# A change to a kernel

A Trainium2 kernel in raw Bass. Each change is traced through the code before it is run; then its result is given, and at the end why.

## The inputs

From the reference program:

~~~python
D_MODEL = 1024
BATCH = 1
SEQ = 512
DEPTH = 1
CHUNK = 64
Q_BLOCK = 128
ROPE_THETA = 10000.0
EPS = 1e-6
GN_EPS = 1e-5
NEG_BIG = -1e30
A_HEADS = 8
A_HEAD_DIM = 64
IDX_HEADS = 8
IDX_DIM = 64
TOPK_MAX = 256
A_WIDTH = A_HEADS * A_HEAD_DIM
R_HEADS = 4
R_QK_DIM = 128
R_V_DIM = 256
R_WIDTH = R_HEADS * R_V_DIM
D_FF = 2816
PLE_DIM = 256
IN_SPLITS = (
    A_HEADS * A_HEAD_DIM,
    A_HEAD_DIM,
    A_HEAD_DIM,
    IDX_HEADS * IDX_DIM,
    IDX_DIM,
    IDX_HEADS,
    R_HEADS * R_QK_DIM,
    R_HEADS * R_QK_DIM,
    R_HEADS * R_V_DIM,
    R_HEADS * R_V_DIM,
    D_MODEL,
    D_MODEL,
)
IN_WIDTH = sum(IN_SPLITS)
N_MIXERS = 4
NORM_EPS = 1e-6
GLA_HEADS = 4
GLA_DK = D_MODEL // 2
GLA_DV = D_MODEL
GLA_RANK = 16
GLA_TAU = 16.0
GLA_CHUNK = 64
GLA_IN = 2 * GLA_DK + 2 * GLA_DV + GLA_RANK
RWKV_HEAD = 64
RWKV_HEADS = D_MODEL // RWKV_HEAD
RWKV_DECAY_RANK = 64
RWKV_A_RANK = 64
RWKV_GATE_RANK = 128
RWKV_GN_EPS = 64e-5
RWKV_SHIFT_MIXES = 6
SB_HEADS = 16
def setup_inputs(seed=0):
    out = dict(first_inputs(seed))
    for name, value in second_inputs(seed + 1).items():
        if name != "x":
            out[name + "_2"] = value
    return out
def setup_inputs(seed=0):
    import zlib
    import numpy as np
    out = dict(_drawn_inputs(seed))
    spreads = {}
    factors = {'ffn1_norm': 3.48,
     'ret_gn': 4.979,
     'ffn2_norm': 3.613,
     'ple_norm': 31.231,
     'l0_gla_out_norm_2': 5.097,
     'l0_norm2_2': 4.155,
     'l0_ffn_conv_b_2': 4.284,
     'final_norm_2': 8.376}
    for name, (base, spread) in spreads.items():
        noise = np.random.default_rng([zlib.crc32(name.encode()), seed]).standard_normal(out[name].shape)
        drawn = base * np.exp(spread * noise) if base else spread * noise
        out[name] = jnp.asarray(drawn.astype(out[name].dtype))
    for name, factor in factors.items():
        out[name] = (out[name] * factor).astype(out[name].dtype)
    return out
~~~

## The kernel

This version passes the check below. Parts that the changes do not touch are left out, as marked.

~~~python
from contextlib import ExitStack
import numpy as np
import concourse.bass as bass
from concourse import mybir
F32 = mybir.dt.float32
F32R = mybir.dt.float32r
I32 = mybir.dt.int32
ALU = mybir.AluOpType
ACT = mybir.ActivationFunctionType
AX_X = mybir.AxisListType.X
P = 128
S = 512
NT = S // P
D = 1024
KD = D // P
FF = 2816
KF = FF // P
CHUNK = 64
TOPK = min(256, S // 4)
TOPK_STEPS = 8
A_HEADS, A_DIM = 8, 64
# ... lines 22 to 31 left out
TAKEN = -3.0e38
RING = 4
# ... lines 34 to 36 left out
SPREAD_AT = (3, 6)
BANKS = 4
POOL_OUT = (0, 1)
HALF = S // 2
# ... lines 41 to 48 stand in the diff
PRODUCTS = ("g1", "s2", "g2", "s3", "s1", "s4", "u2")
TWO_PI = 2.0 * np.pi
PI_A = 6.28125
PI_B = float(np.float32(np.floor((TWO_PI - PI_A) * 2 ** 21) / 2 ** 21))
PI_C = float(np.float32(TWO_PI - PI_A - PI_B))
PI_MAX = 3.1415925
VECTORS = [("ffn1_norm", KD), ("mix_norm", KD), ("ret_gn", KD), ("ffn2_norm", KD), ("ple_norm", KD),
           ("final_norm", KD), ("l0_norm1", KD), ("gla_out_norm", KD), ("l0_norm2", KD), ("final_norm_2", KD),
           ("b_alpha", 4), ("conv_w0", 2 * KF), ("conv_w1", 2 * KF), ("conv_w2", 2 * KF), ("conv_b", 2 * KF)]
COL = {name: sum(n for _, n in VECTORS[:i]) for i, (name, _) in enumerate(VECTORS)}
NCOLS = sum(n for _, n in VECTORS)
C_ID, C_MASK, C_INV_A, C_INV_R, C_SGN_A, C_SGN_R, NCONST = 0, P, P + CHUNK, P + CHUNK + 1, P + CHUNK + 2, P + CHUNK + 3, P + CHUNK + 4
MIX = [("rg", 0, 0), ("kk",), ("iq", 0), ("to", 2, "iq", 1), ("rot", "kk"), ("rot", "iq", 0), ("iq", 1), ("to", 2, "iq", 2),
       ("rot", "iq", 1), ("iq", 2), ("to", 4, "iq", 3), ("rot", "iq", 2), ("iq", 3), ("to", 1, "rq", 0), ("rot", "iq", 3),
       ("rq", 0), ("to", 2, "rg", 0, 1), ("rot", "rq", 0), ("rg", 0, 1), ("rk", 0), ("to", 5, "rva", 0), ("rot", "rk", 0),
       ("rva", 0), ("to", 5, "rq", 1), ("index", 3, 0), ("to", 6, "rq", 1), ("rscore", 0, 0), ("rq", 1), ("rscore", 0, 1),
# ... lines 65 to 120 left out
class Plan:
# ... lines 122 to 125 left out
        self.first = {}
    def up(self, name):
        self.first[name] = (self.slabs, self.tiles)
# ... lines 129 to 133 left out
    def down(self, name):
        self.first[name] = (self.slabs, self.tiles)
# ... lines 136 to 145 left out
        self.first[name] = (self.slabs, self.tiles)
# ... lines 147 to 154 left out
def layer_program(nc, A, out):
# ... lines 156 to 166 left out
    with ExitStack() as ctx:
        def sb(name, shape, dt=F32, on=ctx, side="left"):
            return on.enter_context(nc.sbuf_tensor(name, shape, dt, side=side))
        def sem(name):
            return ctx.enter_context(nc.semaphore(name))
# ... lines 172 to 175 left out
        with ExitStack() as spot:
            hid_raw = sb("hid_raw", [P, LATE, S], F32, spot)
# ... lines 178 to 182 left out
        rstd = sb("rstd", [P, S])
# ... lines 184 to 189 left out
        gate_t, up_t, sq = tmp[:, 0:2, :], tmp[:, 2:4, :], tmp[:, 4:6, :]
# ... lines 191 to 204 left out
        with ExitStack() as region:
# ... lines 206 to 209 left out
            with ExitStack() as inner:
                comb_raw = sb("comb_raw", [P, len(PRODUCTS), QUART, 2, HALF], F32, inner)
# ... lines 212 to 261 left out
        acc = ctx.enter_context(nc.psum_tensor("acc", [P, BANKS, S], F32))
# ... lines 263 to 275 left out
        hi_ready = sem("hi_ready")
        lo_ready = sem("lo_ready")
        slab_used = sem("slab_used")
        half_hi = sem("half_hi")
        half_lo = sem("half_lo")
        sum_made = sem("sum_made")
        sum_hi = sem("sum_hi")
        sum_lo = sem("sum_lo")
# ... lines 284 to 289 stand in the diff
        comb_lo = sem("comb_lo")
        tile_done = sem("tile_done")
        tile_freed = sem("tile_freed")
# ... lines 293 to 310 left out
        prod_ready = sem("prod_ready")
# ... lines 312 to 400 left out
        TABLES = [(C_INV_A, 0.25, cos_a, None), (C_INV_A, 0.0, sin_a, C_SGN_A),
# ... lines 402 to 424 left out
        PAIRS = KF - PLAIN
        COMBS = ("g1", "s1", "s2", "s3", "g2", "s4", "u2")
        def hid(f, k):
            if f == 2:
                return hid_hi[:, k, :], hid_lo[:, k, :]
            if k < EARLY:
                return early_hi[:, k, :], early_lo[:, k, :]
            return late_hi[:, k - EARLY, :], late_lo[:, k - EARLY, :]
        def unit(name, of):
            at = PRODUCTS.index(of)
            return (plan.first[name][0] + at // 2) % RING, slice(at % 2 * UNIT, (at % 2 + 1) * UNIT)
        def raw_unit(name, p, of):
            slot = (plan.first[name][0] + 2 * (p % 2) + (of[0] == "u")) % RING
            return w_raw[:, slot, (int(of[1]) - 1) * UNIT:int(of[1]) * UNIT]
# ... lines 439 to 445 stand in the diff
            return 4 * pair_no(f, p) + ("s2", "s3", "s1", "s4").index(of) + 1
        def part_count(f, p, i):
            return 3 * pair_no(f, p) + i
        def comb_count(f, of):
            return len(COMBS) * f + COMBS.index(of) + 1
        def freed_by(f, name, p, of):
            t0 = plan.first[name][1]
            if p == PLAIN:
                return tile_done, t0 + 2 * PLAIN - RING + PRODUCTS.index(of) // 2 + 1
            if of in ("s4", "u2"):
                return tile_done, t0 + 2 * (p - 1) + ("s4", "u2").index(of) + 1
            return q_done, q_count(f, p - 1, of)
        def bank_of(name, p, part):
            return (plan.first[name][1] + (p % 2 if part == "a" else {"b": 2, "c": 3}[part])) % BANKS
        part_1, part_2, part_3 = sq[:, 0, 0:HALF], sq[:, 0, HALF:S], sq[:, 1, 0:HALF]
        block = ctx.enter_context(nc.Block())
        @block.sync
        def _(sp):
# ... lines 464 to 473 left out
            def load_pairs(f, name, w):
                n0 = plan.first[name][0]
                for p in range(PLAIN, KF):
                    if p >= PLAIN + 2:
                        sp.wait_ge(sum_made, made_count(f, p - 2, "s4"))
                    load(n0 + 2 * p, w[2 * p])
                    load(n0 + 2 * p + 1, w[2 * p + 1])
            def load_first_down(f, name, w):
                n0 = plan.first[name][0]
                for j in range(4 * DOWN_SLABS):
                    if j in (0, 2):
                        sp.wait_ge(sum_made, made_count(f, KF - 2 + j // 2, "s4"))
# ... lines 486 to 524 left out
            for step in MIX:
                n, t = plan.first[step]
                load_mix(n + 6)
                if step[0] in ROPE:
                    z = nth(rope_steps, step)
                    half = 64 if step[0] in ("rq", "rk") else 32
                    sp.wait_ge(tile_freed, t + 1)
                    for g in range(P // half):
                        to, of = g * half, (g ^ 1) * half
                        sp.dma_start(up_t[to:to + half, z % 2, :], gate_t[of:of + half, z % 2, :]).then_inc(swapped[z % 2], 16)
# ... lines 535 to 575 left out
        def _(pool):
# ... lines 577 to 579 left out
            def lo_part(slot, width, count):
                pool.wait_ge(hi_ready, count)
                for at in range(0, width, SLAB // 2):
                    part = slice(at, min(at + SLAB // 2, width))
                    ins = pool.tensor_tensor(w_lo[:, slot, part], w_raw[:, slot, part], w_hi[:, slot, part].bitcast(F32), ALU.subtract)
# ... lines 585 to 600 left out
            def lo_pairs(f, name):
                n0 = plan.first[name][0]
                for p in range(PLAIN, KF):
# ... lines 604 to 609 left out
                    lo_unit(name, p, "g2").then_inc(lo_ready, 1)
                pool.wait_ge(hi_ready, n0 + 2 * KF)
                lo_unit(name, KF - 1, "u2").then_inc(lo_ready, 1)
# ... lines 613 to 630 left out
            for p in range(KD // 2):
                pool.wait_ge(hi_ready, p + 1)
                for two in (slice(0, RING // 2), slice(RING // 2, RING)):
                    ins = pool.tensor_tensor(w_lo[:, two, piece(p)], w_raw[:, two, piece(p)], w_hi[:, two, piece(p)].bitcast(F32), ALU.subtract)
                ins.then_inc(lo_ready, 1)
# ... lines 636 to 639 left out
            for step in MIX:
# ... lines 641 to 644 left out
                if step[0] in ("rv", "rva"):
                    for i in range(2):
                        pool.wait_ge(mean_ready, 2 * step[1] + i + 1)
                        part, mean = rv[:, step[1] % 2, 2 * i:2 * i + 2, :], v_mean[:, 4 * (step[1] % 2) + 2 * i:4 * (step[1] % 2) + 2 * i + 2]
                        pool.tensor_tensor(part, part, mean.unsqueeze(2).to_broadcast([P, 2, R_V]), ALU.add).then_inc(rv_ready, 1)
                if step[0] == "rlo":
                    for half in range(2):
                        pool.wait_ge(split_hi, nth(split_steps, (step, half)) + 1)
                        c = 2 * step[1] + half
                        pool.tensor_tensor(yr_lo[:, c, :], y_sq[:, half, :], yr_hi[:, c, :].bitcast(F32), ALU.subtract).then_inc(yr_ready, 1)
# ... lines 655 to 666 left out
            for c in POOL_OUT:
                pool.tensor_tensor(h[:, c, HALF:S], h[:, c, HALF:S], rstd[:, HALF:S], ALU.mult).then_inc(out_pool, 1)
        @block.scalar
        def _(act):
            done = [0]
            def hi_part(slot, width, count, used):
# ... lines 673 to 675 left out
                act.activation(w_hi[:, slot, 0:width], w_raw[:, slot, 0:width], ACT.Copy).then_inc(hi_ready, 1)
            def split_slabs(upto):
                while done[0] < min(upto, N):
                    n = done[0]
                    used = None
                    if n >= RING:
                        kind, count = plan.release[n - RING]
                        used = (tile_done if kind == "tile" else slab_used, count)
                    hi_part(n % RING, plan.width[n], load_count(n), used)
                    done[0] += 1
            def norm_chunk(k, c, gain, tile=None):
                if tile is not None:
                    act.wait_ge(tile_freed, tile + 1)
                if gain is not None:
                    act.activation(u_hi[:, c, :], h[:, c, :], ACT.Copy, scale=gain).then_inc(u_hi_ready, 1)
# ... lines 691 to 693 left out
                act.activation(square(k, e), h[:, c, :], ACT.Square).then_inc(sq_ready, 1)
            def root_tok(stat):
                act.wait_ge(stat_done, stat)
                act.activation(tok_root[:, 0:NT], aux[:, 0, 0:NT], ACT.Sqrt, bias=eps[:, 0:1], scale=1.0 / D).then_inc(root_ready, 1)
# ... lines 698 to 720 stand in the diff
                    if of[0] == "s":
                        act.wait_ge(sum_made, made_count(f, p, {"s1": "s2", "s2": "s4", "s3": "s3", "s4": "s4"}[of]))
                        src = aux[:, int(of[1]) - 1, :]
                    else:
                        n = n0 + 2 * p + (of[0] == "u")
                        act.wait_ge(raw_loaded[n % RING], load_count(n))
                        src = raw_unit(name, p, of)
                    act.activation(w_hi[:, slot, part], src, ACT.Copy).then_inc(then, 1)
                def split_comb(of):
                    q = PRODUCTS.index(of)
                    act.wait_ge(comb_made, comb_count(f, of))
                    act.activation(comb[:, q, :, 0, :], comb_raw[:, q, :, 1, :], ACT.Copy).then_inc(comb_hi, 1)
                def copy_part(p, i):
                    count = q_count(f, p, ("g1", "s2", "s1")[i - 1])
                    act.wait_ge(q_done, count)
                    act.activation((part_1, part_2, part_3)[i - 1], acc[:, bank_of(name, p, "a"), 0:HALF], ACT.Copy).then_inc(part_copied, 1)
                def right_gate(p):
                    act.wait_ge(tile_done, t0 + 2 * p + 1)
                    act.activation(gate_t[:, p % 2, HALF:S], acc[:, bank_of(name, p, "a"), 0:HALF], ACT.Silu).then_inc(gate_act, 1)
# ... lines 740 to 742 left out
                def period(p):
                    more = p + 1 < KF
                    if p > PLAIN:
                        copy_part(p - 1, 3)
                    unit_hi(p, "s1", sum_hi)
                    copy_part(p, 1)
                    if more:
                        unit_hi(p + 1, "g1", half_hi)
                    if p > PLAIN:
                        right_gate(p - 1)
                    unit_hi(p, "s4", sum_hi)
                    unit_hi(p, "u2", hi_ready)
                    if p > PLAIN:
                        act.wait_ge(tile_freed, t0 + 2 * p)
                    copy_part(p, 2)
# ... lines 758 to 795 stand in the diff
                def conv_col(vector, i2, p, part):
                    return cols[:, bass.ds(i2 + (COL[vector] + part * KF + p), 1)]
                def last_tap(part, dst, i2, p):
                    act.wait_ge(tile_freed, i2 * 2 + (t0 + 2 * p + part + 1))
                    act.activation(dst, (z_gate, z_up)[part][:, 2:2 + S], ACT.Identity, scale=conv_col("conv_w2", i2, p, part),
                                   bias=conv_col("conv_b", i2, p, part)).then_inc(conv_tap, 1)
                def hidden_hi(i2, p):
                    act.wait_ge(prod_ready, i2 + (f * KF + p + 1))
                    act.activation(hid_hi[:, i2 + p, :], conv_v, ACT.Copy).then_inc(prod_hi, 1)
# ... lines 805 to 807 left out
                def pair(i2, p, split_a, split_b, first=False):
                    last_tap(0, y_gate[p % 2], i2, p)
                    split_a()
# ... lines 811 to 817 left out
                with act.Fori(0, rounds) as i:
                    for p in (1, 2):
                        def ahead(j):
# ... lines 821 to 826 left out
            def last_squares(part, tile):
                tok = slice(part * HALF, (part + 1) * HALF)
                act.wait_ge(tile_freed, tile + part + 1)
                act.wait_ge(sq_added, SQ[7] - 2)
                act.activation(sq[:, 1, tok], h[:, KD - 1, tok], ACT.Square).then_inc(sq_ready, 1)
            def ffn_down(name, k, gain):
                n0, t0 = plan.first[name]
                for m in range(KD):
                    if m < KD - 1:
                        split_slabs(n0 + DOWN_SLABS * (m + 1) + RING)
                    if name == "down3" and m == KD - 1:
                        act.wait_ge(sq_ready, SQ[6] + len(POOL_OUT))
                        for c in POOL_OUT:
                            act.activation(h[:, c, :], h[:, c, :], ACT.Copy, scale=col("final_norm_2", c)).then_inc(gained, 1)
# ... lines 841 to 844 left out
                    if name == "down2" and m == KD - 1:
                        split_slabs(plan.first["ple"][0] + 2)
                        act.wait_ge(ple_loaded, 16)
                        for c in range(2):
                            act.activation(p_hi[:, c, :], p_raw[:, c, :], ACT.Copy).then_inc(p_split, 1)
                            act.activation(aux[:, 2 + c, :], p_raw[:, c, :], ACT.Copy).then_inc(plain_copied, 1)
# ... lines 851 to 854 left out
            def table(i):
                dst, scale = TABLES[i][2:]
                act.wait_ge(angle_ready, i + 1)
                act.activation(dst, gate_t[:, 1, :], ACT.Sin, scale=1.0 if scale is None else consts[:, scale:scale + 1]).then_inc(table_ready, 1)
            def split_to_hi(step, half, dst, src):
                act.wait_ge(split_in, nth(made_steps, (step, half)) + 1)
                act.activation(dst, src, ACT.Copy).then_inc(split_hi, 1)
            def col(name, c):
                return cols[:, COL[name] + c:COL[name] + c + 1]
            act.wait_ge(consts_set, 2)
            act.activation(small[:, 4:5], eps[:, 0:1], ACT.Sqrt)
            for p in range(KD // 2):
                act.wait_ge(piece_loaded[p], 16)
                act.activation(w_hi[:, 0:RING, piece(p)], w_raw[:, 0:RING, piece(p)], ACT.Copy).then_inc(hi_ready, 1)
                if p == 0:
                    act.wait_ge(vec_loaded, 16)
                for c in (2 * p, 2 * p + 1):
                    act.wait_ge(x_loaded[c], 16)
                    act.activation(u_hi[:, c, :], h[:, c, :], ACT.Copy, scale=col("ffn1_norm", c)).then_inc(u_hi_ready, 1)
                for c in ((), (0, 1), (2, 3), (4, 5, 6, 7))[p]:
                    norm_chunk(0, c, None)
# ... lines 876 to 882 stand in the diff
            root_tok(2)
            for step in MIX:
                kind = step[0]
                n, t = plan.first[step]
                if kind in GATES:
                    split_slabs(n + PROJECTS[kind][0] + RING)
# ... lines 889 to 892 left out
                elif kind == "gate":
                    buf = up_t[:, 0 if step[1] == "ga" else 1, :]
                    act.wait_ge(tile_freed, plan.first[step[1:]][1] + 1)
                    act.activation(buf, buf, ACT.Sigmoid).then_inc(gate_act, 1)
                elif kind == "index":
                    nk = (step[1] + 1) * P
                    for hd in range(2 * step[2], 2 * step[2] + 2):
# ... lines 900 to 903 left out
                        act.activation(sq[:, j % 2, 0:nk], aux[:, pair_bank(step[2], hd), 0:nk], ACT.Relu, scale=A_DIM ** -0.5).then_inc(idx_relu, 1)
                elif kind == "rsq":
                    act.wait_ge(ry_done, step[1] + 1)
                    for half in range(2):
                        if step[1]:
                            act.wait_ge(yr_ready, 2 * step[1])
                        act.activation(y_sq[:, half, :], aux[:, half, :], ACT.Square).then_inc(ry_sq, 1)
                elif kind == "rsum":
                    act.wait_ge(stat_done, 3 + step[1])
                    act.activation(ret_root, aux[:, 0, 0:NT], ACT.Sqrt, bias=eps[:, 1:2], scale=1.0 / R_V).then_inc(root_ready, 1)
# ... lines 914 to 922 left out
                elif kind == "turn":
                    b, kt = step[1:]
                    for parity in range(2):
                        g = 2 * (pt_base[("attend", b)] + kt) + parity
                        act.wait_ge(pt_done, g + 1)
                        act.activation(pt[g % 4], aux[:, parity, :], ACT.Copy).then_inc(pt_ready, 1)
                elif kind == "attend":
                    b = step[1]
                    act.wait_ge(tile_done, t + 1)
                    act.activation(ya_hi[:, :, blk(b)], acc[:, t % BANKS, :].rearrange("p (c q) -> p c q", c=4), ACT.Copy).then_inc(split_hi, 1)
                elif kind == "mg":
                    split_to_hi(step, 0, mg_hi[:, step[1], :], gate_t[:, step[1] % 2, :])
                elif kind == "wout":
# ... lines 936 to 942 stand in the diff
                act.wait_ge(h_updated, m + 1)
                act.wait_ge(sq_added, SQ[4] + m - 1)
                act.activation(sq[:, m % 2, :], h[:, m, :], ACT.Square).then_inc(sq_ready, 1)
            def gla_hi(c):
# ... lines 947 to 949 left out
                act.activation(u_hi[:, c, :], h[:, c, :], ACT.Copy, scale=small[:, 48 + c:49 + c]).then_inc(u_hi_ready, 1)
            for step in PLE_STEPS:
                n, t = plan.first[step]
                if step[0] == "pgate":
# ... lines 954 to 962 left out
                    act.activation(aux[:, 2 + m % 2, :], gate_t[:, m % 2, :], ACT.Sigmoid).then_inc(gate_act, 1)
# ... lines 964 to 980 left out
            for step in GLA:
# ... lines 982 to 985 left out
                if kind == "alpha":
# ... lines 987 to 989 left out
                    for c in range(G_HEADS):
                        act.wait_ge(al_ln, c + 1)
                        act.activation(al_tmp[c], al_tmp[c], ACT.Exp, scale=-1.0).then_inc(al_ln, 1)
# ... lines 993 to 995 left out
                elif kind == "gpre":
# ... lines 997 to 1000 left out
                    act.activation(gate_t[:, 0, :], gcum[:, r, :], ACT.Exp, scale=1.0 / G_TAU).then_inc(ge_ready, 1)
                    act.activation(gate_t[:, 1, :], gcum[:, r, :], ACT.Exp, scale=-1.0 / G_TAU).then_inc(ge_ready, 1)
                    act.wait_ge(gd_ready, r + 1)
                    act.activation(up_t[:, 0, :], up_t[:, 0, :], ACT.Exp, scale=1.0 / G_TAU).then_inc(ge_ready, 1)
                elif kind == "gsc":
# ... lines 1006 to 1009 left out
                    act.activation(gket[:, :, :], aux[:, 3, :].rearrange("p (a b) -> p a b", a=NT), ACT.Copy).then_inc(gke_ready, 1)
                elif kind == "gout":
# ... lines 1012 to 1019 left out
                    act.activation(head_root[:, NT * r:NT * (r + 1)], head_sq[:, NT * r:NT * (r + 1)], ACT.Sqrt,
                                   bias=eps[:, 0:1], scale=1.0 / G_DV).then_inc(root_ready, 1)
# ... lines 1022 to 1032 left out
            for part in range(2):
# ... lines 1034 to 1036 left out
                act.activation(small[:, 2 * part:2 * part + 2], aux[:, 2 * part:2 * part + 2, 0], ACT.Sqrt,
                               bias=eps[:, 0:1], scale=1.0 / D).then_inc(root_ready, 1)
            act.wait_ge(out_spread, 3)
            act.activation(rstd[:, HALF:S], aux[:, 1, HALF:S], ACT.Copy).then_inc(rstd_copied, 1)
        @block.vector
        def _(dve):
            step_no = [0]
            def link(ins):
                step_no[0] += 1
                ins.then_inc(dve_step, 1)
                dve.wait_ge(dve_step, step_no[0])
            def col(name, c):
                return cols[:, COL[name] + c:COL[name] + c + 1]
# ... lines 1050 to 1077 left out
            def rstd_of_norm(roots, count):
                dve.wait_ge(root_ready, roots)
                inverse_root(rstd[:, :], aux[:, 0, :], 1.0 / D, NORM_EPS, sq[:, 0, :], sq[:, 1, :]).then_inc(rstd_ready, 1)
# ... lines 1081 to 1084 left out
            def rstd_by_token(roots, count, k):
# ... lines 1086 to 1089 left out
                dve.wait_ge(rstd_spread, SPREAD.index(k) + 1)
                dve.tensor_copy(rstd[:, :], aux[:, 1, :]).then_inc(rstd_ready, 1)
                dve.wait_ge(rstd_ready, count)
            def ffn_up(f, name, gain):
                n0, t0 = plan.first[name]
                def hidden_lo(k, src):
                    dve.wait_ge(prod_hi, f * KF + k + 1)
                    hi, lo = hid(f, k)
                    dve.tensor_tensor(lo, src, hi.bitcast(F32), ALU.subtract).then_inc(hid_ready, 1)
                def plain_product(p):
                    dve.wait_ge(gate_act, GATES_FFN[f] + p + 1)
                    dve.wait_ge(tile_freed, t0 + 2 * p + 2)
                    dve.tensor_tensor(up_t[:, p % 2, :], gate_t[:, p % 2, :], up_t[:, p % 2, :], ALU.mult).then_inc(prod_ready, 1)
                    hidden_lo(p, up_t[:, p % 2, :])
                def plain_pair(p):
                    dve.wait_ge(tile_done, t0 + 2 * p + 1)
                    dve.tensor_tensor(gate_t[:, p % 2, :], acc[:, (t0 + 2 * p) % BANKS, :], rstd[:, :], ALU.mult).then_inc(tile_freed, 1)
                    dve.wait_ge(tile_done, t0 + 2 * p + 2)
                    dve.tensor_tensor(up_t[:, p % 2, :], acc[:, (t0 + 2 * p + 1) % BANKS, :], rstd[:, :], ALU.mult).then_inc(tile_freed, 1)
                    plain_product(p)
# ... lines 1110 to 1124 stand in the diff
                    dve.scalar_tensor_tensor(raw_comb("s2"), raw_comb("s1"), -1.0, b22, ALU.mult, ALU.subtract).then_inc(comb_made, 1)
                    dve.tensor_tensor(raw_comb("s3"), b22, b12, ALU.subtract).then_inc(comb_made, 1)
                    dve.wait_ge(comb_made, comb_count(f, "s2"))
                    dve.scalar_tensor_tensor(raw_comb("u2"), raw_comb("s2"), -1.0, b21, ALU.mult, ALU.subtract).then_inc(comb_made, 3)
                def split_comb(of):
                    q = PRODUCTS.index(of)
                    dve.wait_ge(comb_hi, comb_count(f, of))
                    dve.tensor_tensor(comb[:, q, :, 1, :], comb_raw[:, q, :, 1, :], comb[:, q, :, 0, :].bitcast(F32), ALU.subtract).then_inc(comb_lo, 1)
                def add(p, of):
                    if p > PLAIN:
                        dve.wait_ge(sum_lo, sum_count(f, p - 1, of))
                    to = aux[:, int(of[1]) - 1, :]
                    if of in ("s1", "s3"):
                        a, b = raw_unit(name, p, "u1"), raw_unit(name, p, "u2" if of == "s1" else "g1")
                    else:
                        dve.wait_ge(sum_made, made_count(f, p, "s1" if of == "s2" else "s2"))
                        a, b = aux[:, 0 if of == "s2" else 1, :], raw_unit(name, p, "g1" if of == "s2" else "g2")
# ... lines 1142 to 1145 left out
                def sum_low(p, of):
                    slot, part = unit(name, of)
                    dve.wait_ge(sum_hi, sum_count(f, p, of))
                    dve.tensor_tensor(w_lo[:, slot, part], aux[:, int(of[1]) - 1, :], w_hi[:, slot, part].bitcast(F32), ALU.subtract).then_inc(sum_lo, 1)
                def left_gate(p):
                    dve.wait_ge(part_copied, part_count(f, p, 1))
                    dve.wait_ge(q_done, q_count(f, p, "g2"))
                    dve.tensor_tensor(gate_t[:, p % 2, 0:HALF], acc[:, bank_of(name, p, "b"), 0:HALF], part_1, ALU.add).then_inc(tile_freed, 1)
                def right_up(p):
                    dve.wait_ge(part_copied, part_count(f, p, 3))
                    dve.tensor_tensor(up_t[:, p % 2, HALF:S], acc[:, bank_of(name, p, "c"), 0:HALF], part_3, ALU.add).then_inc(right_ready, 1)
                def left_up(p):
                    dve.wait_ge(tile_done, t0 + 2 * p + 2)
                    dve.tensor_tensor(up_t[:, p % 2, 0:HALF], acc[:, bank_of(name, p, "c"), 0:HALF], part_2, ALU.add).then_inc(tile_freed, 1)
# ... lines 1160 to 1167 stand in the diff
                        right_up(p - 1)
                    sum_low(p, "s1")
                    if more:
                        sums_loaded(p + 1)
                        add(p + 1, "s3")
                        add(p + 1, "s1")
                    sum_low(p, "s4")
                    if more:
                        add(p + 1, "s2")
                    if p > PLAIN:
                        left_up(p - 1)
                    if more:
# ... lines 1180 to 1197 stand in the diff
                    for buf in (gate_t, up_t):
                        dve.tensor_tensor(buf[:, 0, :], buf[:, 0, :], rstd[:, :], ALU.mult).then_inc(first_scaled, 1)
                    dve.wait_ge(first_scaled, 2)
                    plain_product(0)
                else:
                    plain_pair(0)
# ... lines 1204 to 1232 stand in the diff
                dve.memset(z_gate[:, 0:2], 0.0)
                dve.memset(z_up[:, 0:2], 0.0)
                def conv_col(vector, i2, p, part):
                    return cols[:, bass.ds(i2 + (COL[vector] + part * KF + p), 1)]
                def evict(part, i2, p):
# ... lines 1238 to 1241 left out
                    dve.tensor_tensor((z_gate, z_up)[part][:, 2:2 + S], acc[:, (t0 + c) % BANKS, :], rstd[:, :], ALU.mult).then_inc(tile_freed, 1)
# ... lines 1243 to 1248 left out
                def product(i2, p):
# ... lines 1250 to 1253 left out
                    dve.tensor_tensor(conv_v, y_gate[p % 2], y_up, ALU.mult).then_inc(prod_ready, 1)
                def hidden_lo(i2, p):
                    dve.wait_ge(prod_hi, i2 + (f * KF + p + 1))
                    dve.tensor_tensor(hid_lo[:, i2 + p, :], conv_v, hid_hi[:, i2 + p, :].bitcast(F32), ALU.subtract).then_inc(hid_ready, 1)
# ... lines 1258 to 1289 left out
            def last_chunk(part):
                t = plan.first["down3"][1] + KD - 1 + part
                tok = slice(part * HALF, (part + 1) * HALF)
# ... lines 1293 to 1295 left out
            def last_roots(part):
# ... lines 1297 to 1304 left out
                dve.scalar_tensor_tensor(diag[:, part * HALF:(part + 1) * HALF].rearrange("p (a b) -> p a b", a=2),
                                         ident.unsqueeze(1).to_broadcast([P, 2, P]), -0.5,
                                         rstd_tok[:, two].unsqueeze(2).to_broadcast([P, 2, P]), ALU.mult, ALU.mult).then_inc(out_diag, 1)
            def scaled(c, part):
                tok = slice(part * HALF, (part + 1) * HALF)
                spread_out = acc[:, (plan.first["down3"][1] + KD + 1 + part) % BANKS, 0:HALF]
                if c in POOL_OUT:
                    dve.tensor_tensor(h[:, c, tok], h[:, c, tok], spread_out, ALU.mult).then_inc(out_ready, 1)
                else:
                    dve.scalar_tensor_tensor(h[:, c, tok], h[:, c, tok], col("final_norm_2", c), spread_out, ALU.mult, ALU.mult).then_inc(out_ready, 1)
# ... lines 1315 to 1346 left out
            for step in MIX:
# ... lines 1348 to 1443 left out
                elif kind == "logits":
# ... lines 1445 to 1453 left out
                    for hd in (2 * u, 2 * u + 1):
                        j = A_HEADS * i + hd
                        dve.wait_ge(lg_done, j + 1)
                        dve.tensor_tensor_reduce(out=probs_of(b, hd), in0=aux[:, pair_bank(u, hd), 0:nk], in1=bias[:, bias_at[b]:bias_at[b] + nk],
                                                 scale=A_DIM ** -0.5, scalar=TAKEN, op0=ALU.add, op1=ALU.max,
# ... lines 1459 to 1581 left out
            for step in GLA:
# ... lines 1583 to 1640 left out
                elif kind == "gsc":
                    r = step[1]
                    dve.wait_ge(gs_done, r + 1)
                    for e in range(2):
# ... lines 1645 to 1647 left out
                        ins = dve.tensor_tensor(gsc[rows, :, rows], gsc[rows, :, rows], consts[rows, C_MASK:C_MASK + CHUNK].unsqueeze(1).to_broadcast([CHUNK, NT, CHUNK]), ALU.mult)
# ... lines 1649 to 1665 left out
                elif kind == "gn":
# ... lines 1667 to 1670 left out
                    for tt in range(NT):
                        ins = dve.tensor_scalar(go[:, r, tt, :], go[:, r, tt, :], head_rstd[:, NT * r + tt:NT * r + tt + 1], None, ALU.mult)
# ... lines 1673 to 1705 left out
        def _(pe):
# ... lines 1707 to 1758 left out
            def final_spread(part):
                tok = slice(part * HALF, (part + 1) * HALF)
# ... lines 1761 to 1765 left out
            def last_down(f, name):
# ... lines 1767 to 1778 left out
                for part in range(2):
                    tok = slice(part * HALF, (part + 1) * HALF)
# ... lines 1781 to 1814 left out
            def first_tiles():
# ... lines 1816 to 1821 left out
                for p in range(2):
                    pe.wait_ge(hi_ready, p + 1)
# ... lines 1824 to 1834 left out
                for j in range(RING):
                    for p in range(2, KD // 2):
                        if j == 0:
                            pe.wait_ge(hi_ready, p + 1)
# ... lines 1839 to 1854 left out
            def ffn_up(k, name):
                n0, t0 = plan.first[name]
                if k == 0:
                    first_tiles()
                for j in range(RING if k == 0 else 0, RING):
                    fm_tile(t0 + j, [(n0 + j, b) for b in range(KD)], u_hi, u_lo, (lambda c: (u_ready, KD * k + c + 1)) if j == 0 else None)
                    if k and j == 0:
                        sums(k)
                if k < 5:
                    f = k // 2
                    for j in range(RING, 2 * PLAIN):
                        fm_tile(t0 + j, [(n0 + j, b) for b in range(KD)], u_hi, u_lo)
                    pairs(f, name)
                    return
                with pe.Fori(1, 2 * KF // RING) as i:
                    for j in range(RING):
                        pe.wait_ge(lo_ready, i * RING + (n0 + j + 1))
                        pe.wait_ge(tile_freed, i * RING + (t0 + j - BANKS + 1))
                        for b in range(KD):
                            last = mm3(acc[:, (t0 + j) % BANKS, :], ((n0 + j) % RING, blk(b)), u_hi[:, b, :], u_lo[:, b, :], b == 0, b == KD - 1)
                        last.then_inc(tile_done, 1)
            def pairs(f, name):
                n0, t0 = plan.first[name]
                def multiply(p, of, part, first):
                    (slot, at), q = unit(name, of), PRODUCTS.index(of)
                    if p == PLAIN:
                        pe.wait_ge(comb_lo, comb_count(f, of))
                    if of[0] == "s":
                        high, low = (sum_hi, sum_count(f, p, of)), (sum_lo, sum_count(f, p, of))
                    elif of == "g1":
                        high, low = (half_hi, pair_no(f, p) + 1), (half_lo, pair_no(f, p) + 1)
                    else:
                        count = n0 + 2 * p + (of == "u2") + 1
                        high, low = (hi_ready, count), (lo_ready, count)
                    o = acc[:, bank_of(name, p, part), 0:HALF]
                    pe.wait_ge(*high)
                    for b in range(QUART):
                        columns = slice(at.start + b * P, at.start + (b + 1) * P)
                        pe.matmul(o, w_hi[:, slot, columns], comb[:, q, b, 1, :], start=first and b == 0, stop=False, skip_group_check=not first)
                        pe.matmul(o, w_hi[:, slot, columns], comb[:, q, b, 0, :], start=False, stop=False, skip_group_check=not first)
                    pe.wait_ge(*low)
                    for b in range(QUART):
# ... lines 1897 to 1924 stand in the diff
                for m in range(KD):
                    o = free_bank(t0 + m)
                    for k in range(KF):
# ... lines 1928 to 2119 left out
            for step in GLA:
# ... lines 2121 to 2149 left out
                elif kind == "gsc":
# ... lines 2151 to 2158 left out
                    for tt in range(NT):
                        for e in range(2):
                            tok = slice(tt * P + e * CHUNK, tt * P + (e + 1) * CHUNK)
# ... lines 2162 to 2254 left out
        elif kind in tiles:
# ... lines 2256 to 2263 left out
        elif step[0] in gt:
# ... lines 2265 to 2307 left out
~~~

## The check

Each version is built for the chip and then run in the instruction-level simulator with its race detector on. The run must end, and the outputs must be finite and agree with the reference within bounds. A version can fail by a data race, a semaphore race, a deadlock, NaN or inf, wrong values, a read of memory that it has not written, or a refusal by the build. The simulator fills memory that was never written with NaN and refuses most reads of bytes that still belong to an earlier tile. The race detector takes semaphore waits and drains, with what follows from them, as order. Queue order serves between TensorE's matmuls and transposes, except in the row-tile case below; on another engine it does not order a compute instruction's write after an earlier compute instruction's read, whatever the distance. It also counts as data races, when nothing orders them, two engines on one PSUM bank and 32-partition quadrant, reads included; two matmuls from different row tiles of one tiling mode into one bank and quadrant; and two Pool instructions in which different Q7 cores both read or both write the same 16 partitions, the cores being counted from each operand's start partition. A wait on an engine's compute instruction covers its earlier compute instructions. Most reads of SBUF or PSUM bytes last written under another tensor's name are refused, padding included.

## Change 1, to the kernel above

~~~diff
--- before.py
+++ after.py
@@ -41,8 +41,8 @@
 SLAB = 8 * P
 DOWN_SLABS = 3
 DOWN_LAST = (KF - 2 * 8) * P
-PLAIN = 4
-EARLY = 8
+PLAIN = 6
+EARLY = PLAIN
 LATE = KF - EARLY
 QUART = KD // 2
 UNIT = QUART * P
@@ -284,6 +284,7 @@
         q_done = sem("q_done")
         part_copied = sem("part_copied")
         right_ready = sem("right_ready")
+        gained_up = sem("gained_up")
         u_normed = sem("u_normed")
         comb_made = sem("comb_made")
         comb_hi = sem("comb_hi")
@@ -439,7 +440,8 @@
         def pair_no(f, p):
             return f * PAIRS + p - PLAIN
         def q_count(f, p, of):
-            return 5 * pair_no(f, p) + ("g1", "s2", "g2", "s3", "s1").index(of) + 1
+            order = ("g1", "s2", "g2", "s3", "s1") if p < KF - 1 else ("g1", "s2", "s1", "g2", "s3")
+            return 5 * pair_no(f, p) + order.index(of) + 1
         def made_count(f, p, of):
             return 4 * pair_no(f, p) + ("s3", "s1", "s2", "s4").index(of) + 1
         def sum_count(f, p, of):
@@ -698,23 +700,24 @@
             def root(k):
                 act.wait_ge(stat_done, k + 1)
                 act.activation(sq[:, 1, :], aux[:, 0, :], ACT.Sqrt, bias=eps[:, 0:1], scale=1.0 / D).then_inc(root_ready, 1)
-            def ffn_up(f, name, down):
+            def ffn_up(f, name, down, norm):
                 n0, t0 = plan.first[name]
                 d0 = plan.first[down][0]
                 def hidden_hi(k, src):
                     act.wait_ge(prod_ready, f * KF + k + 1)
                     act.activation(hid(f, k)[0], src, ACT.Copy).then_inc(prod_hi, 1)
-                def plain_pair(p, split_a, split_b, first=False):
-                    split_a()
-                    if first:
-                        split_b()
+                def plain_gate(p):
+                    if f == 0 and p == 0:
                         act.wait_ge(first_scaled, 1)
                     else:
                         act.wait_ge(tile_freed, t0 + 2 * p + 1)
                     act.activation(gate_t[:, p % 2, :], gate_t[:, p % 2, :], ACT.Silu).then_inc(gate_act, 1)
                     hidden_hi(p, up_t[:, p % 2, :])
-                    if not first:
-                        split_b()
+                def apply_gain():
+                    for c in range(KD):
+                        q = 0 if c < QUART else 2
+                        act.activation(comb_raw[:, q:q + 4:3, c % QUART, 0, :], h[:, c, :].rearrange("p (a b) -> p a b", a=2), ACT.Copy,
+                                       scale=col(norm, c)).then_inc(gained_up, 1)
                 def unit_hi(p, of, then):
                     slot, part = unit(name, of)
                     act.wait_ge(*freed_by(f, name, p, of))
@@ -758,38 +761,58 @@
                     if more:
                         unit_hi(p + 1, "s2", sum_hi)
                         unit_hi(p + 1, "g2", hi_ready)
-                    if PLAIN <= p - 1 < EARLY:
-                        hidden_hi(p - 1, up_t[:, (p - 1) % 2, :])
+                    else:
+                        done[0] = d0
+                        split_slabs(d0 + 1)
                     left_gate(p)
                     if more:
                         unit_hi(p + 1, "s3", sum_hi)
                 def late_hidden(k):
                     act.wait_ge(q_done, q_count(f, KF - 1, ("g1", "s2", "g2", "s3")[(k - EARLY) // 4]))
                     hidden_hi(k, hid_raw[:, k - EARLY, :])
-                for p in range(PLAIN):
-                    ahead = n0 + RING + 2 * p
-                    if p < PLAIN - 2:
-                        plain_pair(p, lambda: split_slabs(ahead + 1), lambda: split_slabs(ahead + 2), f == 0 and p == 0)
-                    elif p == PLAIN - 2:
-                        plain_pair(p, lambda: (split_comb("g1"), split_comb("s1"), split_comb("s2")),
-                                   lambda: (unit_hi(PLAIN, "g1", half_hi), unit_hi(PLAIN, "s2", sum_hi), split_comb("s3")))
-                    else:
-                        plain_pair(p, lambda: (unit_hi(PLAIN, "g2", hi_ready), unit_hi(PLAIN, "s3", sum_hi), split_comb("g2")),
-                                   lambda: (split_comb("s4"), split_comb("u2")))
+                if f == 0:
+                    split_slabs(n0 + 6)
+                    apply_gain()
+                    plain_gate(0)
+                else:
+                    split_slabs(n0 + 5)
+                    plain_gate(0)
+                    split_slabs(n0 + 6)
+                    apply_gain()
+                split_slabs(n0 + 7)
+                plain_gate(1)
+                split_slabs(n0 + 9)
+                for of in ("g1", "s1", "s2"):
+                    split_comb(of)
+                plain_gate(2)
+                split_slabs(n0 + 10)
+                for of in ("s3", "g2"):
+                    split_comb(of)
+                split_slabs(n0 + 11)
+                for of in ("s4", "u2"):
+                    split_comb(of)
+                plain_gate(3)
+                split_slabs(n0 + 12)
+                plain_gate(4)
+                unit_hi(PLAIN, "g1", half_hi)
+                unit_hi(PLAIN, "s2", sum_hi)
+                unit_hi(PLAIN, "g2", hi_ready)
+                unit_hi(PLAIN, "s3", sum_hi)
+                plain_gate(5)
                 for p in range(PLAIN, KF):
                     period(p)
+                copy_part(KF - 1, 3)
                 for k in range(EARLY, EARLY + 4):
                     late_hidden(k)
-                copy_part(KF - 1, 3)
-                done[0] = d0
-                act.wait_ge(q_done, q_count(f, KF - 1, "s1"))
+                act.wait_ge(q_done, q_count(f, KF - 1, "s3"))
                 split_slabs(d0 + 2)
                 for k in range(EARLY + 4, EARLY + 8):
                     late_hidden(k)
                 right_gate(KF - 1)
+                split_slabs(d0 + 3)
                 for k in range(EARLY + 8, KF - 1):
                     late_hidden(k)
-                split_slabs(d0 + 3)
+                split_slabs(d0 + 4)
                 late_hidden(KF - 1)
             def conv_up(f, name):
                 n0, t0 = plan.first[name]
@@ -876,7 +899,7 @@
             done[0] = RING
             root_tok(1)
             act.activation(small[:, 4:5], eps[:, 0:1], ACT.Silu)
-            ffn_up(0, "up1", "down1")
+            ffn_up(0, "up1", "down1", "ffn1_norm")
             act.wait_ge(hid_ready, KF)
             act.dma_start(gate_t[:, 0, :].bitcast(I32), A["positions"]).then_inc(pos_loaded, 16)
             ffn_down("down1", 1, lambda m: col("mix_norm", m))
@@ -936,7 +959,7 @@
                     norm_chunk(2, step[1], col("ffn2_norm", step[1]), t)
                 split_slabs(n + PROJECTS.get(kind, (0, 0))[0] + RING)
             root(6)
-            ffn_up(1, "up2", "down2")
+            ffn_up(1, "up2", "down2", "ffn2_norm")
             ffn_down("down2", 3, lambda m: col("ple_norm", m))
             root_tok(8)
             def gla_square(m):
@@ -1110,15 +1133,14 @@
                 def raw_comb(of):
                     return comb_raw[:, PRODUCTS.index(of), :, 1, :]
                 def normalize():
-                    for c in range(KD):
-                        lo, hi = (0, 3) if c < QUART else (2, 5)
-                        for half, q in enumerate((lo, hi)):
-                            tok = slice(half * HALF, (half + 1) * HALF)
-                            ins = dve.scalar_tensor_tensor(comb_raw[:, q, c % QUART, 1, :], h[:, c, tok], col(gain, c), rstd[:, tok],
-                                                           ALU.mult, ALU.mult)
-                        ins.then_inc(u_normed, 1)
+                    for i, q in enumerate((0, 3, 2, 5)):
+                        if i % 2 == 0:
+                            dve.wait_ge(gained_up, KD * f + (i // 2 + 1) * QUART)
+                        tok = slice(i % 2 * HALF, (i % 2 + 1) * HALF)
+                        dve.tensor_tensor(comb_raw[:, q, :, 1, :], comb_raw[:, q, :, 0, :], rstd[:, tok].unsqueeze(1).to_broadcast([P, QUART, HALF]),
+                                          ALU.mult).then_inc(u_normed, 1)
                 def combine():
-                    dve.wait_ge(u_normed, KD * (f + 1))
+                    dve.wait_ge(u_normed, 4 * (f + 1))
                     b11, b12, b21, b22 = (raw_comb(of) for of in ("g1", "s3", "g2", "s4"))
                     dve.tensor_tensor(raw_comb("s1"), b11, b12, ALU.subtract).then_inc(comb_made, 2)
                     dve.wait_ge(comb_made, comb_count(f, "s1"))
@@ -1160,8 +1182,7 @@
                 def product(p):
                     dve.wait_ge(gate_act, GATES_FFN[f] + p + 1)
                     dve.wait_ge(tile_freed, t0 + 2 * p + 2)
-                    to = up_t[:, p % 2, :] if p < EARLY else hid_raw[:, p - EARLY, :]
-                    dve.scalar_tensor_tensor(to, up_t[:, p % 2, :], -1.0, gate_t[:, p % 2, :], ALU.mult, ALU.mult).then_inc(prod_ready, 1)
+                    dve.scalar_tensor_tensor(hid_raw[:, p - EARLY, :], up_t[:, p % 2, :], -1.0, gate_t[:, p % 2, :], ALU.mult, ALU.mult).then_inc(prod_ready, 1)
                 def period(p):
                     more = p + 1 < KF
                     if p > PLAIN:
@@ -1180,18 +1201,16 @@
                         add(p + 1, "s4")
                     if p > PLAIN:
                         product(p - 1)
-                    if PLAIN <= p - 1 < EARLY:
-                        hidden_lo(p - 1, up_t[:, (p - 1) % 2, :])
                     if more:
                         sum_low(p + 1, "s2")
                     left_gate(p)
                     if more:
                         sum_low(p + 1, "s3")
                 def late_hidden(k):
-                    if k < EARLY + 6:
-                        dve.wait_ge(q_done, q_count(f, KF - 1, "s3" if k < EARLY + 2 else "s1"))
-                    else:
-                        dve.wait_ge(tile_done, t0 + 2 * (KF - 1) + (1 if k < EARLY + 10 else 2))
+                    if k < EARLY + 4:
+                        dve.wait_ge(q_done, q_count(f, KF - 1, "s1"))
+                    elif k < EARLY + 12:
+                        dve.wait_ge(tile_done, t0 + 2 * (KF - 1) + (1 if k < EARLY + 8 else 2))
                     hidden_lo(k, hid_raw[:, k - EARLY, :])
                 if f == 0:
                     dve.wait_ge(tile_freed, 2)
@@ -1204,29 +1223,29 @@
                 plain_pair(1)
                 normalize()
                 combine()
-                split_comb("g1")
                 plain_pair(2)
-                split_comb("s1")
-                split_comb("s2")
+                for of in ("g1", "s1", "s2"):
+                    split_comb(of)
+                plain_pair(3)
+                for of in ("s3", "g2", "s4", "u2"):
+                    split_comb(of)
                 sums_loaded(PLAIN)
                 for of in ("s3", "s1", "s2", "s4"):
                     add(PLAIN, of)
+                plain_pair(4)
                 sum_low(PLAIN, "s2")
-                split_comb("s3")
-                plain_pair(3)
                 sum_low(PLAIN, "s3")
-                for of in ("g2", "s4", "u2"):
-                    split_comb(of)
+                plain_pair(5)
                 for p in range(PLAIN, KF):
                     period(p)
-                late_hidden(EARLY)
-                late_hidden(EARLY + 1)
+                for k in range(EARLY, EARLY + 4):
+                    late_hidden(k)
                 right_up(KF - 1)
-                for k in range(EARLY + 2, EARLY + 6):
+                for k in range(EARLY + 4, EARLY + 8):
                     late_hidden(k)
                 left_up(KF - 1)
                 product(KF - 1)
-                for k in range(EARLY + 6, KF):
+                for k in range(EARLY + 8, KF):
                     late_hidden(k)
             def conv_up(f, name):
                 t0 = plan.first[name][1]
@@ -1897,28 +1916,48 @@
                         columns = slice(at.start + b * P, at.start + (b + 1) * P)
                         ins = pe.matmul(o, w_lo[:, slot, columns], comb[:, q, b, 0, :], start=False, stop=b == QUART - 1, skip_group_check=not first)
                     return ins
-                def finish(p):
-                    pe.wait_ge(part_copied, part_count(f, p, 3))
-                    multiply(p, "s4", "a", False).then_inc(tile_done, 1)
-                    pe.wait_ge(right_ready, pair_no(f, p) + 1)
-                    multiply(p, "u2", "c", False).then_inc(tile_done, 1)
-                for p in range(PLAIN, KF):
+                def bank_a(p):
                     if p < PLAIN + 2:
                         pe.wait_ge(tile_freed, t0 + 2 * PLAIN - BANKS + p - PLAIN + 1)
                     else:
                         pe.wait_ge(gate_act, GATES_FFN[f] + p - 1)
                     multiply(p, "g1", "a", True).then_inc(q_done, 1)
-                    if p > PLAIN:
-                        finish(p - 1)
+                def second(p):
                     pe.wait_ge(part_copied, part_count(f, p, 1))
                     multiply(p, "s2", "a", False).then_inc(q_done, 1)
+                def bank_b(p):
                     pe.wait_ge(tile_freed, t0 + 2 * p - 1)
                     multiply(p, "g2", "b", True).then_inc(q_done, 1)
+                def bank_c(p):
                     pe.wait_ge(tile_freed, t0 + 2 * p)
                     multiply(p, "s3", "c", True).then_inc(q_done, 1)
+                def third(p):
                     pe.wait_ge(part_copied, part_count(f, p, 2))
                     multiply(p, "s1", "a", False).then_inc(q_done, 1)
-                finish(KF - 1)
+                def gate_end(p):
+                    pe.wait_ge(part_copied, part_count(f, p, 3))
+                    multiply(p, "s4", "a", False).then_inc(tile_done, 1)
+                def up_end(p):
+                    pe.wait_ge(right_ready, pair_no(f, p) + 1)
+                    multiply(p, "u2", "c", False).then_inc(tile_done, 1)
+                for p in range(PLAIN, KF - 1):
+                    bank_a(p)
+                    if p > PLAIN:
+                        gate_end(p - 1)
+                        up_end(p - 1)
+                    second(p)
+                    bank_b(p)
+                    bank_c(p)
+                    third(p)
+                bank_a(KF - 1)
+                gate_end(KF - 2)
+                second(KF - 1)
+                up_end(KF - 2)
+                third(KF - 1)
+                bank_b(KF - 1)
+                bank_c(KF - 1)
+                gate_end(KF - 1)
+                up_end(KF - 1)
                 pe.wait_ge(gate_act, GATES_FFN[f] + KF - 1)
             def ffn_down(f, name):
                 n0, t0 = plan.first[name]
~~~

### Trace

1. The hunks, in order.
 - Constants: `PLAIN` 4 to 6, `EARLY = PLAIN` (8 to 6), so `LATE` 14 to 16 and `PAIRS` 18 to 16.
 - New semaphore `gained_up`.
 - `q_count`: another order for p = 21.
 - Scalar `ffn_up`: `plain_gate`, `apply_gain` (writes `comb_raw[..., 0, :]`), an earlier split of down slab 0, a new schedule for the plain pairs and the tail.
 - Call sites: a gain name is passed.
 - Vector: `normalize` now makes four wide multiplies; `combine` waits 4 per FFN; `product` writes only `hid_raw`; new schedule and tail.
 - Tensor: `pairs` is reordered for the last pair.

2. Space. `hid_raw` is `[P, LATE, S]` fp32: 14·2048 = 28672 bytes becomes 32768. The early hid tensors shrink from 8 to 6 chunks and the late ones grow from 14 to 16. Their allocations are in left-out lines, and `hid_raw` lives in a scoped stack, so the total cannot be formed. Growth is about 4 KiB at most in that scope. One semaphore is added.

3. `q_count` against the issue order. For p < 21 the tensor queue does g1, s2, g2, s3, s1, which matches. For p = 21 the calls are `bank_a` (g1), `second` (s2), `third` (s1), `bank_b` (g2), `bank_c` (s3), which matches the new tuple. `copy_part` i = 2 waits on s2 and i = 3 on s1; both indices follow `order`.

4. Slot reuse through `freed_by`. For p == PLAIN it asks `tile_done` ≥ t0 + 12 − 4 + at//2 + 1: g1 and s2 (at 0, 1) need plain tile 8, and s1/s4 (at 4, 5) need tile 10. `unit` maps to `(plan.first[name][0] + at // 2) % RING`, slots 0..3 relative to n0. Plain slabs n0..n0+11: slab n0+8 is slot 0 (12 % 4 = 0 keeps the phase). So slot 0's last reader is tile t0+8, with done count t0+9 = t0+8+0+1. It agrees.

5. The plain splits on Scalar. `split_slabs(n0 + 12)` converts the last plain slab n0+11, needing slab n0+7 released (tile 7). The preceding instruction is `plain_gate(3)`, which waits `tile_freed` ≥ t0+7, then `hidden_hi(3)`, which needs product 3, hence tile 7 freed. No cycle there. Earlier: for f == 0 `split_slabs(n0+6)` needs tiles 0 and 1 done; `first_tiles` makes them with 4 slabs already split. `split_slabs(n0+9)` needs tile 4, whose slab n0+4 is split and whose bank (t0+4)%4 needs tile 0 freed, by Vector's first pair. `plain_gate(1)` precedes; it needs tiles 2 and 3. Fine.

6. Vector against Scalar in the plain part. Vector: pair 0, pair 1, normalize, combine, pair 2, split_comb(g1,s1,s2), pair 3, split_comb(s3,g2,s4,u2), sums, pair 4, lows, pair 5. `plain_pair(1)` waits `gate_act` for p = 1 and `prod_hi`; Scalar reaches them after `apply_gain`, which depends on `h` and on nothing from Vector shown. `plain_pair(2)` waits tile 4, 5 and `gate_act` p = 2; Scalar's `plain_gate(2)` stands after `split_comb("g1","s1","s2")`, which waits `comb_made`, and Vector has combined by then. `split_comb` on Vector waits `comb_hi` g1, s1, s2, already issued. `plain_pair(3)`: Scalar's `plain_gate(3)` follows s3, g2, s4, u2, whose `comb_made` counts are all raised by `combine`. `comb_count` uses COMBS order g1, s1, s2, s3, g2, s4, u2; Scalar and Vector both follow it.

7. Could the `sums` stall? `add(PLAIN, ...)` reads raw pair slabs from slots of `w_raw`. `load_pairs` loads n0+12 onward into slots of `w_raw`; those loads wait for the plain slabs' raw use in lines left out. Raw slab n0+12 reuses slot 0 after n0+8 is converted on Scalar and subtracted on Pool. Scalar splits n0+9 before `plain_gate(2)` and n0+12 only after `plain_gate(3)`. `sums_loaded(6)` on Vector needs slabs n0+12 and n0+13, and those need n0+8 and n0+9 converted; Scalar converts n0+9 after `plain_gate(2)`, and that needs tile 5 of pair 2 only. Pool must write the low parts, and its slot wait needs tile 5 for n0+9. Closes. Vector's pair 4 then waits tiles 8 and 9; tile 8's bank needs tile 4 freed by pair 2. Closes.

8. `aux` hazard: `add` writes `aux[:, 0..3, :]`. `aux` banks are also read by `root` for the norm, over long before. For f = 0, PLAIN's first add was likewise unguarded by `sum_lo`.

9. `apply_gain` writes and readers. `comb_raw[:, q:q + 4:3, c % QUART, 0, :]` with q = 0 gives indices 0, 3; with q = 2 the slice 2:6:3 gives 2, 5. Output shape is [P, 2, 256], input `h` as (a b), a = 2: [P, 2, 256]. Half 0 goes to q = 0 (g1), half 1 to 3 (s3); this matches (0, 3), (2, 5). Is field `[..., 0, :]` sharing storage with `comb`? `split_comb` writes `comb[:, q, :, 0, :]` and `comb[:, q, :, 1, :]` while reading `comb_raw[:, q, :, 1, :]`. The definition of `comb` is left out, yet the name `comb_raw` with a two-wide field that only half is used indicates that `comb` is an F32R view of the same bytes: Vector writes low over the raw field 1 in place, and Scalar puts high in field 0.

10. Then field 0 of q = 0, 2, 3, 5 must be read by `normalize` before `split_comb` overwrites it. Scalar's `split_comb("g1")` waits `comb_made` ≥ 7f+1. That is raised by 2 on s1 after `u_normed` ≥ 4(f+1), which covers all four reads. Ordered.

11. WAR across FFNs: at f = 1 Scalar writes field 0, last read by the tensor engine in FFN 0 as `comb[:, q, b, 0, :]`. Scalar then passed `tile_done` waits for the down tiles, far later. Does anything else, such as the mixer, live in those bytes under another name? `comb_raw` is allocated in `inner` inside `region`, whose bytes the mixer's tensors may share. Formerly Vector's writes came at this time, after `rstd`; now Scalar's come after `root(6)`, `split_slabs(n0+5)` and `plain_gate(0)` for f = 1, which waits `tile_freed` t0+1 on Vector, whose queue is after all mixer Vector work. Tensor reads of mixer tensors precede tile t0. Pool and DMA readers precede the normalised stream. For f = 0 nothing precedes.

12. `h` reads: Scalar reads `h` before its update in the down pass; Vector updates `h` after down tiles whose hid inputs come after `gained_up`. Ordered. For f = 0, `h` was loaded under Scalar's own `x_loaded` waits. `col(norm, c)` is defined later in the Scalar function, before the calls.

13. `rstd` in `normalize`: pair 0 already used it on Vector. `gained_up` target for i = 0: 8f+4, for i = 2: 8f+8; Scalar adds 8 per FFN. Broadcast operand [P, 4, 256] matches output [P, 4, 256]. Both are SBUF operands on Vector.

14. Lifetime of `up_t` for `product`: p ≥ 6 writes `hid_raw[:, p-6]`, 0..15, inside LATE 16. `hid_raw` from FFN 0 being overwritten in FFN 1 is far apart, and its bytes' other tenants are left out. Hid raw shares bytes with `late_hi`/`late_lo` perhaps; Scalar's `late_hidden` in place of field, so timing matters: the waits on `q_done` in `late_hidden` suggest that late_hi and late_lo alias `comb` bytes. Four chunks per product released.

15. Test that: Scalar k = 6..9 waits g1, 10..13 s2, 14..17 g2, 18..21 s3 of p = 21. Vector: k = 6..9 waits s1, 10..17 tile_done first (s4), and 18..21 unguarded, after `left_up` waited second tile_done (u2). A region per product of 4·2·256·4 = 8192 bytes is four 2048-byte chunks. PRODUCTS order: g1, s2, g2, s3, s1, s4, u2, 8192 each: late_hi takes 16 chunks = products 0..3, exactly g1, s2, g2, s3; late_lo takes s1, s4, u2 as 4 each: k = 6..9 s1, 10..13 s4, 14..17 u2, 18..21 beyond.

16. Does k = 14..17 of Vector write u2's bytes after only s4 is done? The condition gives `1 if k < EARLY + 8 else 2`: EARLY + 8 = 14, so k = 14..17 uses 2, the u2 tile. Correct; 10..13 uses 1. Closes.

17. Scalar `late_hidden` k order: 6..9 (g1), then s3 wait, then the rest. All releases hold. `late_hidden` k = 20 waits product 20; Vector issues it in period(21), before `left_gate(21)`. Vector's late 6..9 needs `prod_hi` 10, issued after Scalar's `copy_part(21, 3)`, which needs s1; Tensor's `third(21)` precedes g2. Tensor's g2 then waits `tile_freed` ≥ t0+41, and s3 ≥ t0+42.

18. The tail for cycles. Scalar period(21): `copy_part(20,3)`, s1, `copy_part(21,1)`, `right_gate(20)`, s4, u2, wait `tile_freed` t0+42, `copy_part(21,2)`, `split_slabs(d0+1)`, `left_gate(21)`. `copy_part(21,2)` releases `third`; `tile_freed` t0+42 comes from Vector's `left_up(20)` after `up_end(20)`, issued earlier. Tensor g1, `gate_end(20)`, `second`, which needs `copy_part(21,1)`, needing q g1 only, then `up_end(20)`, needing `right_ready` from Vector. Closes.

19. Scalar `left_gate(21)` waits Vector's `left_gate(21)`: `q_done` g2 at p = 21. Tensor must do `third(21)` first, which needs `copy_part(21,2)`, already past. Its `split_slabs(d0+1)`, though, stands between: it needs `plan.release` of slab d0−4 and raw data. d0−4 is slot of pair 20, whose release count sits in left-out Plan lines.

20. Slot of d0: pair slabs are n0..n0+43, so d0 = n0+44 and slot 0 relative, which holds g1 and s2. At p = 21 s2 must finish; `copy_part(21,2)` has just waited on q s2. So overwriting slot 0 of `w_hi` is ordered. d0+1 is slot 1, g2 and s3, guarded by q s3. d0+2 is slot 2, s1 and s4, after `right_gate(21)`'s tile. d0+3 is slot 3, u2: `split_slabs(d0+4)` follows late_hidden 14..20, with no direct u2 wait except the release entry.

21. `hidden_hi(20)` follows product 20 only, so u2 must be guarded by the plan's release in a left-out line, as it was before with `split_slabs(d0+3)`. Formerly the tail split only d0, d0+1, then d0+2; d0+3 was left to `ffn_down`'s `split_slabs(n0 + 3 + RING)`. Now d0+3 comes before `late_hidden(21)`. Its release must not need the down pass; as slab d0−1, u2 releases at up's last tile. No cycle. The d0 raw loads wait `made_count(f, 20, "s4")` and later; d0's raw slot 0 holds pair 20's gate slab. The Pool's low writes for d0 follow `hi_ready`.

22. Pool order: `lo_pairs` ends with `pool.wait_ge(hi_ready, n0 + 2 * KF)`, i.e. n0+44, met by u2 of 21. `hi_ready` now rises for d0 before or after; the wait is ≥, from one engine in order. Pool's `lo_unit(name, KF - 1, "u2")` and then d0's low. Does d0's hi at Scalar touch w_lo? No. Pool's w_lo slot 0 waits are left out; g1 and s2 low uses ended before the hi was issued, and Pool waits `hi_ready`.

23. Weighing. Counts, banks, aliases and the tail close on printed lines: `bank_of` for p = 21 keeps a = 1, b = 2, c = 3, relative to t0. The riskiest new access is `apply_gain` into field 0, closed by `dve.wait_ge(gained_up, ...)` and `u_normed` ≥ 4(f+1). What stays open is space and the early split of d0, whose plan lines are not printed. The forecast is a pass.

Verdict before the run: it passes the check (chance of passing: 68 in 100).

### Result

The version failed with a data race.

~~~text
PsumBankConflict: PSUM bank conflict (core 0): DVE READ(acc) and the earlier PE WRITE(acc) both use PSUM bank 3, partitions 0-31, and nothing orders them: the earlier instruction is PE instruction #1627 and engine DVE is only synchronized with PE instructions through #1615.
Prior Instruction I-9721 :  PE Matmult out=[dt.float32@acc_set+1536:[[2048, 128], [1, 256]]] in=[dt.float32r@comb_set+7680:[[14336, 128], [1, 256]], dt.float32r@w_lo_set+1920:[[4096, 128], [1, 128]]] start_tensor_calc=False stop_tensor_calc=True tile_size=(128, 128) tile_position=(0, 0)  update:S[q_done]++1
Current Instruction I-5102 : DVE TensorTensor wait:S[part_copied]>=48 out=[dt.float32@tmp_set+1792:[[3072, 128], [1, 256]]] in=[dt.float32@acc_set+1536:[[2048, 128], [1, 256]], dt.float32@tmp_set+2560:[[3072, 128], [1, 256]]] op=AluOpType.add  update:S[right_ready]++1
~~~

## Trying a fix

The Vector instruction is `right_up(21)` of FFN 0: its wait for 48 equals `part_count(0, 21, 3)` = 3·15 + 3. It reads `bank_of(name, 21, "c")`, bank 3. The Tensor write takes `comb` at 7680 = 3·2048 + 3·512, the last block of product s3, in that bank. Part 3 is copied after s1. Formerly s1 followed s3, so that wait also covered s3. The changed last-pair order calls `third(21)` before `bank_b(21)` and `bank_c(21)`: s1 gives `q_done` 78, s3 gives 80, and nothing makes `right_up` wait for 80. The read needs a wait for s3 itself. Placing it in `right_up` keeps the new order; `left_gate` already names g2, while `left_up` and `right_gate` wait for finished tiles.

~~~diff
--- before.py
+++ after.py
@@ -1176,4 +1176,5 @@
                 def right_up(p):
                     dve.wait_ge(part_copied, part_count(f, p, 3))
+                    dve.wait_ge(q_done, q_count(f, p, "s3"))
                     dve.tensor_tensor(up_t[:, p % 2, HALF:S], acc[:, bank_of(name, p, "c"), 0:HALF], part_3, ALU.add).then_inc(right_ready, 1)
                 def left_up(p):
~~~

The wait reaches 80 for pair 21 of FFN 0 and orders the whole s3 write before the read; for earlier pairs s3 precedes s1, so it is already met. No cycle arises: s3 of pair 21 needs `left_up(20)` and low parts that Vector issued in earlier periods. Counts and space stay. Left open are the early split of the first down slab and the bytes of `comb_raw` in FFN 1, which the first failure may have hidden. Chance of passing: 84 in 100.

The patched version passed the check.

The run confirms that the wait for s3 closes the race and that no second fault lay behind it in the simulator; the patched version was not run on a chip. The patch cures the fault. For pairs before the last the wait is already implied by s1, so it adds no order there. It gives up no part of the new product order, and the printed readers of banks a and b need no such mend.

## Why change 1 failed

Of its engine's compute work, a count raised by compute instructions proves only those instructions and the compute instructions that their engine issued before them; it also proves what the engine had waited for by then. The deciding rule is in the Trainium skill's page on PSUM: a TensorE write and a VectorE read of one bank and quadrant at once raise `PSUM_COLLISION`, and colliding reads return wrong data. Before the change s1 was the fifth product of every pair, so part 3's copy also vouched for s3. A run on a chip could end with that error and wrong values if the two overlap. An early read would also take an incomplete sum.

The trace in hindsight. No step visited `right_up(KF - 1)`. Step 3 showed that s1 now precedes g2 and s3, but checked only that the `q_count` indices matched. It did not list which consumers had used s1's completion as proof of s3's. Step 17 even noted that `third(21)` precedes g2, and step 23 then falsely closed "Counts, banks, aliases and the tail" without pairing each bank's readers with its writers; the banks did not close in the tail.

No other wait supplies the order. Scalar's wait for s3 comes after its `late_hidden` 6..9, and Vector's `late_hidden` 6..9 waits only for `prod_hi` of those chunks and for s1. The patched version names s3 in `right_up` itself.

Three smaller errors: step 7 says Scalar splits n0+9 before `plain_gate(2)`, but `split_slabs(n0 + 9)` ends at slab n0+8. Step 21 says u2 was guarded before with `split_slabs(d0+3)`, but that call ended at slab d0+2, whose slot held s1 and s4; its next sentence has it right. Step 15 puts Vector's k = 10..17 all on s4's `tile_done`; step 16 corrects it.

To carry over. When a change reorders products whose completions share one counted semaphore, list every reader that took a later product's count as proof of an earlier one, unchanged lines included. For each, check that the new order still puts the writer of what it reads before that count, or that another wait orders the two.
